# A change to a kernel

A Trainium2 kernel in Tile for eight cores. Each change is traced through the code before it is run; then its result is given, and at the end why.

## The inputs

From the reference program:

~~~python
D_MODEL = 1024
BATCH = 1
SEQ = 512
DEPTH = 1
GRID_W = 64
CTX_LEN = 256
N_MOD = 6
EPS = 1e-6
NEG_INF = -1e30
D_MIX = D_MODEL
NA_HEAD_DIM = 64
D_NA = D_MIX // 2
NA_HEADS = D_NA // NA_HEAD_DIM
NA_WIN_H = 8
NA_WIN_W = 16
RPB_H = 2 * NA_WIN_H - 1
RPB_W = 2 * NA_WIN_W - 1
D_HY = D_MIX // 4
HY_ORDER = 2
HY_SHORT = 3
HY_EMB = 33
HY_FILT = 64
HY_FAST_DECAY = 0.3
HY_SLOW_DECAY = 1.5
HY_TARGET = 1e-2
D_CF = D_MIX - D_NA - D_HY
CF_KERNEL = 31
D_IN = 3 * D_NA + (HY_ORDER + 1) * D_HY + 2 * D_CF
N_EXPERTS = 16
EC_CAPACITY = 2
EXPERT_FF = 2 * D_MODEL
kernel_name = 'hybrid_na_hyena_conformer_ecmoe_dit'
~~~

## The kernel

This version passes the check below. Parts that the changes do not touch are left out, as marked.

~~~python
import math
import numpy as np
from concourse import mybir, bass
BF = mybir.dt.bfloat16
F16 = mybir.dt.float16
F32 = mybir.dt.float32
I32 = mybir.dt.int32
ALU = mybir.AluOpType
AF = mybir.ActivationFunctionType
# ... lines 10 to 16 stand in the diff
        "b_mod": (None, ALLC),
        "na_rpb": (None, ALLC, None, None),
        "expert_w1": (None, ALLC, None, None),
        "expert_w3": (None, ALLC, None, None),
        "expert_w2": (None, ALLC, None, None),
    }
def dbg(nc, name, ap):
    pass
def _consts():
    p = np.arange(128)
    c32 = np.zeros((128, 524), np.float32)
    c32[:, 0:128] = np.eye(128)
    c32[:, 128:256] = (p[:, None] % 64 == p[None, :] % 64)
    c32[:, 256:384] = (p[None, :] == (p[:, None] + 64) % 128)
    c32[:, 384:448] = np.arange(64)[None, :]
    f = np.arange(4)[None, :] * 128 + p[:, None]
    half = np.pi * (f + 0.5) / 1024.0
# ... lines 34 to 47 stand in the diff
    c16[:, 800:832] = 1.0 / 256.0
    c16[:, 832:960] = 1.0
    a = np.arange(512)
    ang = 2 * np.pi * (((2 * a[:, None] + 1) * (2 * a[None, :] + 1)) % 4096) / 4096.0
    cs = np.stack([np.cos(ang), np.sin(ang)]).reshape(2, 4, 128, 512).transpose(2, 0, 1, 3)
    cs = np.ascontiguousarray(cs).astype(np.float16)
    pos = np.arange(512, dtype=np.float32)[:, None]
    t = pos / np.float32(511)
    fb = np.linspace(1e-4, 15, 16, dtype=np.float32)[None, :]
    an = fb * np.float32(2.0 * math.pi) * pos / np.float32(512)
    zt = np.concatenate([t, np.cos(an), -np.sin(an)], axis=1).T.astype(np.float32)
    rate = np.abs(np.linspace(math.log(1e-2) / 1.5, math.log(1e-2) / 0.3, 256, dtype=np.float32))
    dec = np.exp(-t * rate[None, :]).astype(np.float32)
    dec2 = np.stack([dec, dec], 0)
    dec2[1, 0, :] = 0.0
    dec2 = dec2.reshape(2, 4, 128, 8, 32).transpose(3, 2, 1, 0, 4)
    return c32, c16, cs, np.ascontiguousarray(zt), np.ascontiguousarray(dec2).reshape(8 * 128, 256)
def kernel(tc, ins, outs):
    nc = tc.nc
    V, S, T, P, Q = nc.vector, nc.scalar, nc.tensor, nc.gpsimd, nc.sync
    h32, h16, hcs, hzt, hdec = _consts()
    d32 = nc.inline_tensor(h32, name="c32")
    d16 = nc.inline_tensor(h16, name="c16")
    dcs = nc.inline_tensor(hcs, name="cs16")
    dzt = nc.inline_tensor(hzt, name="zt32")
    ddec = nc.inline_tensor(hdec, name="dec32")
    pid = nc.sync.partition_id()
    pers = tc.alloc_tile_pool(name="pers", bufs=1)
    mem = tc.alloc_tile_pool(name="mem", bufs=1)
    psg = tc.alloc_tile_pool(name="psg", bufs=4, space=bass.MemoryType.PSUM)
    psb = tc.alloc_tile_pool(name="psb", bufs=2, space=bass.MemoryType.PSUM)
    K = 1024
    def gps(name):
        return psg.tile([128, 512], F32, name=name, tag="g")
    def gps16(name):
        return psg.tile([128, 1024], F16, name=name, tag="g")
    def ptile(shape, dt, name):
        return pers.tile(shape, dt, name=name)
    def at(kb, shape, dt, name):
        return mem.tile(shape, dt, name=name, offset=int(kb * K))
    def rsqrt(v, y, a, src, scale, eps, iters=2):
        V.tensor_scalar(v, src, scale, eps, op0=ALU.mult, op1=ALU.add)
        V.tensor_scalar(y.bitcast(I32), v.bitcast(I32), 1, None, op0=ALU.logical_shift_right)
        V.tensor_scalar(y.bitcast(I32), y.bitcast(I32), -1.0, 1597463007.0, op0=ALU.mult, op1=ALU.add)
        for _ in range(iters):
            V.tensor_tensor(a, y, y, op=ALU.mult)
            V.scalar_tensor_tensor(a, a, -0.5, v, op0=ALU.mult, op1=ALU.mult)
            V.scalar_tensor_tensor(y, a, 1.5, y, op0=ALU.add, op1=ALU.mult)
        return y
    def rsqrt1(v, y, a, src, scale, eps, iters=2):
        V.tensor_scalar(v, src, scale, eps, op0=ALU.mult, op1=ALU.add)
        V.tensor_scalar(y.bitcast(I32), v.bitcast(I32), 1, None, op0=ALU.logical_shift_right)
        V.tensor_scalar(y.bitcast(I32), y.bitcast(I32), -1.0, 1597463007.0, op0=ALU.mult, op1=ALU.add)
        for _ in range(iters):
            V.scalar_tensor_tensor(a, y, v, y, op0=ALU.mult, op1=ALU.mult)
            V.tensor_scalar(a, a, -0.5, 1.5, op0=ALU.mult, op1=ALU.add)
            V.tensor_tensor(y, a, y, op=ALU.mult)
        return y
    ct = ptile([128, 2, 8], BF, "ct")
    wmod = at(64, [128, 8, 768], BF, "wmod")
    xn = at(76, [128, 6, 1024], BF, "xn")
    win = at(116, [128, 8, 352], BF, "win")
    k16 = ptile([128, 1024], F16, "k16")
    k32 = ptile([128, 524], F32, "k32")
    bmod = ptile([128, 6], BF, "bmod")
    n1g = ptile([128, 8], BF, "n1g")
    n2g = ptile([128, 8], BF, "n2g")
    zt = at(92, [33, 512], F32, "zt")
    f1 = ptile([33, 64], BF, "f1")
    f2 = ptile([64, 64], BF, "f2")
    f3 = ptile([64, 4, 32], BF, "f3")
    fv = ptile([64, 3], BF, "fv")
    dec = at(94, [128, 4, 2, 32], F32, "dec")
    rpb = ptile([31, 15], BF, "rpb")
    hsw = ptile([97, 3, 3, 32], BF, "hsw")
    hyd = ptile([128, 2, 32], BF, "hyd")
    wb = ptile([128, 8, 32], BF, "wb")
    cfb = ptile([128, 1], BF, "cfb")
    lng = ptile([128, 2, 8], BF, "lng")
    dk = ptile([97, 3, 96], BF, "dk")
    csm = at(128, [128, 2, 4, 512], F16, "csm")
    rw = ptile([128, 8, 16], BF, "rw")
    wout = at(136, [128, 8, 1024], BF, "wout")
    xo = ptile([128, 512], BF, "xo")
# ... lines 132 to 142 stand in the diff
    V.memset(warm[:], 0.0)
    glu = at(166, [128, 544], F16, "glu")
    up = at(161, [97, 514], F16, "up")
    V.memset(glu[:], 0.0)
    V.memset(up[0:96, 0:1], 0.0)
    V.memset(up[0:96, 513:514], 0.0)
    V.memset(wb[96:128, 7, :], 0.0)
    P.memset(dk[96:97], 0.0)
    ones128 = ptile([128, 128], F32, "ones128")
    P.memset(ones128[:], 1.0)
# ... lines 153 to 200 stand in the diff
    perm = k32[:, 256:384]
    iota64 = k32[:, 384:448]
    cosw = k32[:, 448:452]
    sinw = k32[:, 452:456]
    tcol = k32[:, 456:460]
    wmask = k32[:, 460:524]
    toks = k16[:, 128:640]
    delta4 = k16[:, 768:800]
# ... lines 209 to 228 stand in the diff
    wo = ins["w_out"][0]
    Q.dma_start(out=wout[0:64], in_=wo[0:512, :].rearrange("(r p) d -> p r d", p=64))
    Q.dma_start(out=wout[64:96], in_=wo[512:768, :].rearrange("(r p) d -> p r d", p=32))
    Q.dma_start(out=wout[96:128], in_=wo[768:1024, :].rearrange("(r p) d -> p r d", p=32))
    w13load(8, 16)
    g1f = ptile([33, 64], F32, "g1f")
    g2f = ptile([64, 64], F32, "g2f")
    g3f = ptile([64, 128], F32, "g3f")
# ... lines 237 to 244 stand in the diff
    csl = ptile([128, 8, 2], F16, "csl")
    V.tensor_scalar(csl[:].rearrange("p k c -> p c k"), cs2[:], 0.5, None, op0=ALU.mult)
# ... lines 247 to 262 stand in the diff
            T.matmul(pm[:, 2 * j:2 * j + 2], wmod[:, k, 128 * j:128 * j + 128], csl[:, k, :], start=(k == 0), stop=(k == 7))
    ml = ptile([128, 6, 2], F32, "ml")
    mall = ptile([128, 8, 12], F32, "mall")
    V.tensor_tensor(ml[:], pm[:, 0:12].rearrange("p (j c) -> p j c", c=2), bmod[:].unsqueeze(2).to_broadcast([128, 6, 2]), op=ALU.add)
    with tc.collective(replica_groups=GROUPS, shared_outs=[mall[:]], sems=1) as cc:
# ... lines 268 to 303 stand in the diff
    pvg = phv[:, 512:1024]
    def ptx(k):
        pt = gps("ptx")
        for t in range(4):
            T.matmul(pt[:, 128 * t:128 * t + 128], xn[:, t, 128 * k:128 * k + 128], dgs[:, t, :], start=True, stop=True)
        if k % 2 == 0:
            S.activation(xt[:, k, 0:512], pt[:], AF.Identity, bias=mod(0)[:, k:k + 1], scale=am[:, 0, k:k + 1])
        else:
            V.tensor_scalar(xt[:, k, 0:512], pt[:], am[:, 0, k:k + 1], mod(0)[:, k:k + 1], op0=ALU.mult, op1=ALU.add)
    def proj(k):
        T.matmul(pha, win[:, k, 0:128], xt[:, k, 0:512], start=(k == 0), stop=(k == 7))
        T.matmul(pvg[0:96, :], win[:, k, 256:352], xt[:, k, 0:512], start=(k == 0), stop=(k == 7))
    for k in range(4):
        ptx(k)
    for k in range(8):
# ... lines 319 to 328 stand in the diff
    cfbf = ptile([128, 1], F32, "cfbf")
# ... lines 330 to 335 stand in the diff
    S.copy(up[0:96, 1:513], pha[0:96, :])
    V.tensor_scalar(sg[cq], sg[cq], 0.5, 0.5, op0=ALU.mult, op1=ALU.add)
    V.tensor_tensor(glu[cq, 12:524], pha[cq, :], sg[cq], op=ALU.mult)
# ... lines 339 to 348 stand in the diff
            k = 2 * k2 + kh
            for t in range(2):
                T.matmul(pt[:, 256 * kh + 128 * t:256 * kh + 128 * t + 128], xn[:, 4 + t, 128 * k:128 * k + 128], dgs[:, 4 + t, :], start=True, stop=True)
        for kh in range(2):
            k = 2 * k2 + kh
            if k2 % 2 == 0:
# ... lines 355 to 390 stand in the diff
    fb = at(154, [128, 4, 2, 64], F32, "fb")
    V.tensor_tensor(fb[:].rearrange("p t d (o c) -> p (t d) o c", o=2),
                    pf3[:].rearrange("p (td o c) -> p td o c", td=8, o=2),
                    dec[:].rearrange("p t d c -> p (t d) c").unsqueeze(2).to_broadcast([128, 8, 2, 32]), op=ALU.mult)
    pvt = gps16("pvt")
    for t in range(6):
        T.transpose(pvt[:, 64 * t:64 * t + 64], vT[:, 128 * t:128 * t + 128], k16[0:64, 0:64])
    vn = at(173.5, [128, 6, 64], F16, "vn")
    S.copy(vn[:].rearrange("p t c -> p (t c)"), pvt[:, 0:384])
    dbg(nc, "qT", qT[:])
    dbg(nc, "kT", kT[:])
    dbg(nc, "vn", vn[:])
    g1b = at(164, [128, 512], F16, "g1b")
    pgbs = []
    for hh in range(2):
        pgb = gps("pgb")
        T.matmul(pgb[:], k16[:, 832:960], dg1[:, 4 * hh:4 * hh + 4, :].rearrange("p a b -> p (a b)"), start=True, stop=True)
        pgbs.append(pgb)
    for hh in range(2):
        S.copy(g1b[64 * hh:64 * hh + 64, :], pgbs[hh][64 * hh:64 * hh + 64, :])
    w13load(16, 32)
    pmf = at(156, [128, 2, 4, 64], F16, "pmf")
    P.tensor_tensor(pmf[:, 0], fb[:, :, 0, :], fb[:, :, 1, :], op=ALU.add)
    V.tensor_tensor(pmf[:, 1], fb[:, :, 0, :], fb[:, :, 1, :], op=ALU.subtract)
# ... lines 415 to 417 left out
    def spec(a):
        pk = gps("pk")
        for ft in range(4):
            for cs in range(2):
                for kt in range(4):
                    T.matmul(pk[:, (cs * 4 + ft) * 64:(cs * 4 + ft) * 64 + 64], csm[:, cs, kt, 128 * ft:128 * ft + 128],
# ... lines 424 to 430 left out
        dst = (krr if a == 0 else kki)[:, :, 0].rearrange("p o f c -> p f o c")
# ... lines 432 to 489 left out
    def hy_c(n):
# ... lines 491 to 498 left out
        V.tensor_tensor(zs[:], pcv[:, 0:128].rearrange("p (t c) -> p t c", t=4), hz["dz"][:], op=ALU.add)
        zo = ptile([128, 4, 32], F32 if n == 0 else F16, f"zo{n}")
        V.tensor_tensor(zo[:], zs[:], un[:, :, 32 * n:32 * n + 32], op=ALU.mult)
        hz["z"] = zo[:]
    def hy_d():
        z = hz["z"]
        pht = gps("pht")
        for t in range(4):
            T.matmul(pht[64:96, 128 * t:128 * t + 128], z[:, t, :], id16, start=True, stop=True)
        S.copy(msrc[64:96].rearrange("p s t -> p (s t)"), pht[64:96, :])
    lnh = ptile([128, 2, 8], F32, "lnh")
    V.tensor_scalar(lnh[cq], lng[cq], 0.5, None, op0=ALU.mult)
    cen = at(185.5, [128, 8, 64], F32, "cen")
    def ln_a():
        pmu = gps("pmu")
        for r in range(8):
            T.matmul(pmu[cq, 0:64], c256[cq], cfin[cq, r, :], start=(r == 0), stop=(r == 7))
        V.tensor_tensor(cen[cq], cfin[cq], pmu[cq, 0:64].unsqueeze(1).to_broadcast([32, 8, 64]), op=ALU.subtract)
        csq = at(187.5, [128, 8, 64], F16, "csq")
        S.activation(csq[cq], cen[cq], AF.Square)
        hz["csq"] = csq
    def ln_b():
        csq = hz["csq"]
        pvr = gps("pvr")
        for r in range(8):
            T.matmul(pvr[cq, 0:64], c256[cq], csq[cq, r, :], start=(r == 0), stop=(r == 7))
        cr = ptile([128, 3, 64], F32, "cr")
        hz["rc"] = rsqrt(cr[cq, 0, :], cr[cq, 1, :], cr[cq, 2, :], pvr[cq, 0:64], 1.0, 1e-6)
    def ln_c():
        P.tensor_tensor(cen[cq], cen[cq], hz["rc"].unsqueeze(1).to_broadcast([32, 8, 64]), op=ALU.mult)
        P.tensor_tensor(cen[cq], cen[cq], lnh[cq, 0, :].unsqueeze(2).to_broadcast([32, 8, 64]), op=ALU.mult)
        P.tensor_tensor(cen[cq], cen[cq], lnh[cq, 1, :].unsqueeze(2).to_broadcast([32, 8, 64]), op=ALU.add)
        cth2 = at(179, [128, 8, 64], F16, "cth2")
        S.activation(cth2[cq], cen[cq], AF.Tanh)
        V.scalar_tensor_tensor(mixr[cq], cth2[cq], 1.0, cen[cq], op0=ALU.add, op1=ALU.mult)
    hz["z"] = un[:, :, 64:96]
# ... lines 535 to 540 stand in the diff
    dbg(nc, "kki", kki[:])
    att_b(0)
    hy_b(0)
    att_a(2)
    att_c(0)
    att_b(1)
# ... lines 547 to 556 left out
    hy_d()
    att_b(3)
    ln_c()
    att_c(3)
    dbg(nc, "msrc", msrc[:])
    with tc.collective(replica_groups=GROUPS, shared_outs=[mixr[0:96]], sems=1) as cc:
# ... lines 563 to 578 stand in the diff
    dg2 = at(154, [128, 8, 128], F16, "dg2")
    g2b = at(157, [128, 1024], F16, "g2b")
    P.tensor_tensor(dg2[:], id16.unsqueeze(1).to_broadcast([128, 8, 128]), mod(5).unsqueeze(2).to_broadcast([128, 8, 128]), op=ALU.mult)
    pgbs = []
    for hh in range(2):
        pgb = gps("pgb2")
        T.matmul(pgb[:], k16[:, 832:960], dg2[:, 4 * hh:4 * hh + 4, :].rearrange("p a b -> p (a b)"), start=True, stop=True)
        pgbs.append(pgb)
    for hh in range(2):
        S.copy(g2b[:, 512 * hh:512 * hh + 512], pgbs[hh][:])
    dbg(nc, "mixr", mixr[:])
    pxo = gps("pxo")
    for r in range(8):
        for hh in range(2):
            T.matmul(pxo[64 * hh:64 * hh + 64, :], mixr[:, r, :], wout[:, r, 512 * hh:512 * hh + 512], start=(r == 0), stop=(r == 7))
    x2 = at(152, [128, 512], F32, "x2")
    V.tensor_tensor(x2[:], pxo[:], g1b[:], op=ALU.mult)
    V.tensor_tensor(x2[:], x2[:], xo[:], op=ALU.add)
    dbg(nc, "x2", x2[:])
    jk3 = at(161, [128, 512], F32, "jk3")
    s2 = ptile([128, 1], F32, "s2")
    S.activation(jk3[:], x2[:], AF.Square, accum_out=s2[:])
    px2 = gps("px2")
    for c in range(4):
        T.transpose(px2[:, 128 * c:128 * c + 128], x2[:, 128 * c:128 * c + 128], id32)
    pst = gps("pst")
    T.matmul(pst[:, 0:1], m2, s2[:], start=True, stop=True)
    x2t = at(159, [128, 4, 128], F32, "x2t")
    S.copy(x2t[:].rearrange("p a b -> p (a b)"), px2[:])
    r2 = ptile([128, 3], F32, "r2")
# ... lines 609 to 685 stand in the diff
            for mi in range(2):
                for f in range(2):
                    o = (2 * mi + f) * 64
                    for k in range(8):
                        T.matmul(pf[:, o:o + 64], w13[e, fc, mi][:, k, 128 * f:128 * f + 128], xe[:, k, e, :], start=(k == 0), stop=(k == 7))
            sl_ = at(182.5 + 0.5 * (fc % 2), [128, 128], F32, f"sl{fc % 2}")
            S.activation(sl_[:], pf[:, 0:128], AF.Silu)
# ... lines 693 to 701 stand in the diff
    ffn1(0, 0, 3)
    gather(1)
# ... lines 704 to 724 stand in the diff
        inc = cc.remote_dma_broadcast_einops(gmat[:], gsrc[:], remote_sem=recv, rearrange="R P S F -> S P R F")
        cc.wait_inc(recv, inc, acquire=[gmat[:]])
    ffn1(1, 0, 8)
    xf = at(154, [128, 512], F32, "xf")
    ss3 = ptile([128, 2], F32, "ss3")
    epsb = ptile([128, 1], F32, "epsb")
# ... lines 731 to 733 left out
    def py_mm(q, hf):
        if hf == 0:
            hz["py"] = gps("py")
        py = hz["py"]
        for fk in range(8 * hf, 8 * hf + 8):
            for e in range(2):
                T.matmul(py[64 * e:64 * e + 64, 0:256], hT[:, e, fk, :], w2t[q, e, hf][:, fk % 8, :], start=(fk == 0), stop=(fk == 15))
    def y_send(q):
        yq = at(183.5 + 0.5 * (q % 2), [128, 256], BF, f"yq{q % 2}")
        V.scalar_tensor_tensor(yq[:], hz["py"][:, 0:256], gate[:], g2b[:, 256 * q:256 * q + 256], op0=ALU.mult, op1=ALU.mult)
        yall = at(136 + 4 * q, [128, 8, 256], BF, f"yall{q}")
        with tc.collective(replica_groups=GROUPS, shared_outs=[yall[:]], sems=1) as cc:
            (recv,) = cc.sems
            inc = cc.remote_dma_broadcast_einops(yall[:], yq[:], remote_sem=recv, repeat="R p f -> S p R f")
            cc.wait_inc(recv, inc, acquire=[yall[:]])
        yalls[q] = yall
    def combine(q):
        pc = gps("pc")
        hs = slice(64 * (q // 2), 64 * (q // 2) + 64)
        for r in range(8):
            T.matmul(pc[hs, 0:256], gmat[:, r, :], yalls[q][:, r, :], start=(r == 0), stop=(r == 7))
# ... lines 755 to 766 stand in the diff
    T.matmul(pst2[:, 0:1], m2, ss3[:, 1:2], start=False, stop=True)
    r3 = ptile([128, 2], F32, "r3")
    S.activation(r3[:, 0:1], pst2[:, 0:1], AF.Sqrt, scale=1.0 / 1024, bias=epsb[:])
    V.reciprocal(r3[:, 1:2], r3[:, 0:1])
    fo = at(184.5, [128, 512], BF, "fo")
    V.scalar_tensor_tensor(fo[:], xf[:], r3[:, 1:2], fng[:], op0=ALU.mult, op1=ALU.mult)
    fall = at(128, [128, 8, 512], BF, "fall")
    with tc.collective(replica_groups=GROUPS, shared_outs=[fall[:]], sems=1) as cc:
        (recv,) = cc.sems
        inc = cc.remote_dma_broadcast_einops(fall[:], fo[:], remote_sem=recv, repeat="R p f -> S p R f")
        cc.wait_inc(recv, inc, acquire=[fall[:]])
    for hh in range(2):
        Q.dma_start(out=outs[0][0].rearrange("(r t) d -> t r d", t=64)[:, :, 512 * hh:512 * hh + 512], in_=fall[64 * hh:64 * hh + 64])
# ... lines 780 to 782 left out
~~~

## The check

Each version is built for the chip and then run in the instruction-level simulator with its race detector on. The run must end, and the outputs must be finite and agree with the reference within bounds. A version can fail by a data race, a semaphore race, a deadlock, NaN or inf, wrong values, a read of memory that it has not written, or a refusal by the build. The simulator fills memory that was never written with NaN and refuses most reads of bytes that still belong to an earlier tile. Tile gives a tile its slot at its first write; tiles of one tag take their slots in the order in which the code first writes them, while other ready work may be reordered; a deadlock over slots is found when the kernel is built.

## Change 1, to the kernel above

~~~diff
--- before.py
+++ after.py
@@ -10,7 +10,7 @@
 AX = mybir.AxisListType
 GROUPS = [list(range(8))]
 ALLC = ("core_a", "core_b", "hbm")
-PI_LO = 3.1415925
+SIN_IN = 0.9999996
 def input_shard_spec():
     return {
         "w_mod": (None, None, ALLC),
@@ -34,14 +34,15 @@
     c32[:, 448:452] = np.cos(half) / 512.0
     c32[:, 452:456] = np.sin(half) / 512.0
     j = np.arange(4)[None, :]
-    c32[:, 456:460] = (2 * j + (p[:, None] // 64)) * 64 + p[:, None] % 64
+    c32[:, 456:460] = (p[:, None] // 16) * 64 + j * 16 + p[:, None] % 16
     col = np.arange(64)
     c0 = np.clip(col - 8, 0, 48)
     ok = (col[None, :] >= c0[:, None]) & (col[None, :] < c0[:, None] + 16)
     c32[:, 460:524] = np.where(ok, 0.0, -1e30)[p % 64]
     c16 = np.zeros((128, 1024), np.float16)
     c16[:, 0:128] = np.eye(128)
-    c16[:, 128:640] = np.arange(512)[None, :]
+    n = np.arange(512)
+    c16[:, 128:640] = ((n % 128) // 16 * 64 + n // 128 * 16 + n % 16)[None, :]
     for jj in range(31):
         c16[jj, 640 + 78 - jj] = 1.0
     c16[:, 768:800] = (p[:, None] % 32 == np.arange(32)[None, :])
@@ -132,11 +133,12 @@
     fng = ptile([128, 512], BF, "fng")
     cq = slice(96, 128)
     fl = []
-    def front(eng, out, in_, pace=4):
+    def front(eng, out, in_, big=False):
         i = eng.dma_start(out=out, in_=in_)
-        if pace and len(fl) >= pace:
-            tc.add_manual_dep(i.ins, fl[-pace].ins.name, mybir.DependencyInfo(mybir.DependencyClass.Sync, mybir.DependencyReason.DATA), reason="pace")
-        fl.append(i)
+        if big:
+            if len(fl) >= 3:
+                tc.add_manual_dep(i.ins, fl[-3].ins.name, mybir.DependencyInfo(mybir.DependencyClass.Sync, mybir.DependencyReason.DATA), reason="pace")
+            fl.append(i)
     man = tc.manual_schedule()
     man.__enter__()
     warm = ptile([128, 1], F32, "warm")
@@ -153,48 +155,55 @@
     P.memset(up[96:97, :], 1.0)
     cth = ptile([128, 2, 8], F32, "cth")
     S.activation(cth[:, 0, 0:1], warm[:], AF.Tanh)
-    front(Q, ct[:, 0, :], ins["c"][0].rearrange("(k p) -> p k", p=128), 0)
-    front(Q, ct[:, 1, :], ins["c_ctx"][:].rearrange("(k p) -> p k", p=128), 0)
+    front(Q, ct[:, 0, :], ins["c"][0].rearrange("(k p) -> p k", p=128))
+    front(Q, ct[:, 1, :], ins["c_ctx"][:].rearrange("(k p) -> p k", p=128))
     wms = ins["w_mod"][0].rearrange("(k p) f -> p k f", p=128)
     for hh in range(4):
-        front(Q, wmod[:, 2 * hh:2 * hh + 2, :], wms[:, 2 * hh:2 * hh + 2, :], 0)
+        Q.dma_start(out=wmod[:, 2 * hh:2 * hh + 2, :], in_=wms[:, 2 * hh:2 * hh + 2, :])
     S.dma_start(out=k16[:], in_=d16[:, :])
     S.dma_start(out=zt[:], in_=dzt[:, :])
     S.dma_start(out=f1[:], in_=ins["hy_filt_w1"][0])
     S.dma_start(out=fv[:, 0:1], in_=ins["hy_filt_b1"][0].unsqueeze(1))
     S.dma_start(out=fv[:, 1:2], in_=ins["hy_filt_freq"][0].unsqueeze(1))
+    S.dma_start(out=rpb[:], in_=ins["na_rpb"][0, 0].rearrange("a b -> b a"))
     S.dma_start(out=bmod[:], in_=ins["b_mod"][0].rearrange("(j p) -> p j", p=128))
-    front(Q, xn[:, 0, :], ins["x"][0, 0:128, :])
-    front(Q, f2[:], ins["hy_filt_w2"][0], 0)
-    front(Q, xn[:, 1, :], ins["x"][0, 128:256, :])
-    front(Q, fv[:, 2:3], ins["hy_filt_b2"][0].unsqueeze(1), 0)
-    front(Q, xn[:, 2, :], ins["x"][0, 256:384, :])
-    front(Q, rpb[:], ins["na_rpb"][0, 0].rearrange("a b -> b a"), 0)
-    front(Q, xn[:, 3, :], ins["x"][0, 384:512, :])
-    front(Q, n1g[:], ins["norm1_g"][0].rearrange("(k p) -> p k", p=128), 0)
+    front(Q, xn[:, 0, :], ins["x"][0, 0:128, :], True)
+    front(Q, f2[:], ins["hy_filt_w2"][0])
+    front(Q, xn[:, 1, :], ins["x"][0, 128:256, :], True)
+    front(Q, fv[:, 2:3], ins["hy_filt_b2"][0].unsqueeze(1))
+    front(Q, xn[:, 2, :], ins["x"][0, 256:384, :], True)
+    front(Q, xn[:, 3, :], ins["x"][0, 384:512, :], True)
+    front(Q, n1g[:], ins["norm1_g"][0].rearrange("(k p) -> p k", p=128))
+    wsrc = ins["w_in"][0].rearrange("(k p) f -> p k f", p=128)
+    wcols = [(0, 32, 32, 1536), (32, 32, 32, 1792), (64, 32, 32, 2048), (96, 32, 32, 2304), (320, 32, 32, 2560),
+             (256, 64, 64, 1024), (128, 64, 64, 0), (192, 64, 64, 512)]
+    for dst, w, mul, base in wcols[0:6]:
+        front(Q, win[:, :, dst:dst + w], wsrc[:, :, bass.ds(pid * mul + base, w)], True)
     for t in range(2):
-        front(Q, xn[:, 4 + t, :], ins["ctx"][0, t * 128:(t + 1) * 128, :])
-    wsrc = ins["w_in"][0].rearrange("(k p) f -> p k f", p=128)
-    for dst, w, mul, base in [(0, 32, 32, 1536), (32, 32, 32, 1792), (64, 32, 32, 2048), (96, 32, 32, 2304), (320, 32, 32, 2560),
-                              (256, 64, 64, 1024), (128, 64, 64, 0), (192, 64, 64, 512)]:
-        front(Q, win[:, :, dst:dst + w], wsrc[:, :, bass.ds(pid * mul + base, w)])
-    front(Q, k32[:], d32[:, :])
-    front(Q, f3[:], ins["hy_filt_w3"][0].rearrange("p (g c) -> p g c", g=4)[:, :, bass.ds(pid * 32, 32)], 0)
-    front(Q, dec[:].rearrange("p a b c -> p (a b c)"), ddec[bass.ds(pid * 128, 128), :], 0)
-    front(Q, csm[:], dcs[:, :, :, :])
-    front(Q, hsw[0:96], ins["hy_short_w"][0].rearrange("k (g c) -> k g c", g=3)[:, :, bass.ds(pid * 32, 32)].partition_broadcast(96), 0)
-    front(Q, dk[96:97, 1, :].rearrange("p (g c) -> p g c", g=3), ins["hy_short_b"].rearrange("o (g c) -> o g c", g=3)[:, :, bass.ds(pid * 32, 32)], 0)
+        front(Q, xn[:, 4 + t, :], ins["ctx"][0, t * 128:(t + 1) * 128, :], True)
+    for dst, w, mul, base in wcols[6:8]:
+        front(Q, win[:, :, dst:dst + w], wsrc[:, :, bass.ds(pid * mul + base, w)], True)
+    front(Q, k32[:], d32[:, :], True)
     cfw = ins["cf_dw_w"][0]
+    tiny = [(hsw[0:96], ins["hy_short_w"][0].rearrange("k (g c) -> k g c", g=3)[:, :, bass.ds(pid * 32, 32)].partition_broadcast(96)),
+            (dk[96:97, 1, :].rearrange("p (g c) -> p g c", g=3), ins["hy_short_b"].rearrange("o (g c) -> o g c", g=3)[:, :, bass.ds(pid * 32, 32)])]
     for s in range(4):
-        src = cfw[0:28, :].rearrange("(m s) c -> s m c", s=4)[s]
-        front(Q, wb[32 * s:32 * s + 32, 0:7, :], src[:, bass.ds(pid * 32, 32)].partition_broadcast(32), 0)
+        wsl = cfw[0:28, :].rearrange("(m s) c -> s m c", s=4)[s]
+        tiny.append((wb[32 * s:32 * s + 32, 0:7, :], wsl[:, bass.ds(pid * 32, 32)].partition_broadcast(32)))
         if s < 3:
-            front(Q, wb[32 * s:32 * s + 32, 7:8, :], cfw[28 + s:29 + s, bass.ds(pid * 32, 32)].partition_broadcast(32), 0)
-    front(Q, cfb[cq, :], ins["cf_dw_b"][0, bass.ds(pid * 32, 32)].unsqueeze(1), 0)
-    front(Q, hyd[:], ins["hy_bias_d"][0][:, bass.ds(pid * 32, 32)].partition_broadcast(128), 0)
-    front(Q, n2g[:], ins["norm2_g"][0].rearrange("(k p) -> p k", p=128), 0)
-    front(Q, lng[cq, 0, :], ins["cf_ln_g"][0].rearrange("(r p) -> p r", p=32), 0)
-    front(Q, lng[cq, 1, :], ins["cf_ln_b"][0].rearrange("(r p) -> p r", p=32), 0)
+            tiny.append((wb[32 * s:32 * s + 32, 7:8, :], cfw[28 + s:29 + s, bass.ds(pid * 32, 32)].partition_broadcast(32)))
+    tiny.append((cfb[cq, :], ins["cf_dw_b"][0, bass.ds(pid * 32, 32)].unsqueeze(1)))
+    tiny.append((f3[:], ins["hy_filt_w3"][0].rearrange("p (g c) -> p g c", g=4)[:, :, bass.ds(pid * 32, 32)]))
+    tiny.append((dec[:].rearrange("p a b c -> p (a b c)"), ddec[bass.ds(pid * 128, 128), :]))
+    tiny.append((hyd[:], ins["hy_bias_d"][0][:, bass.ds(pid * 32, 32)].partition_broadcast(128)))
+    tiny.append((lng[cq, 0, :], ins["cf_ln_g"][0].rearrange("(r p) -> p r", p=32)))
+    tiny.append((lng[cq, 1, :], ins["cf_ln_b"][0].rearrange("(r p) -> p r", p=32)))
+    tiny.append((rw[:], ins["router_w"][0].rearrange("(k p) e -> p k e", p=128)))
+    tiny.append((n2g[:], ins["norm2_g"][0].rearrange("(k p) -> p k", p=128)))
+    def tinies(n):
+        for _ in range(n):
+            if tiny:
+                front(Q, *tiny.pop(0))
     id16 = k16[:, 0:128]
     id32 = k32[:, 0:128]
     m2 = k32[:, 128:256]
@@ -209,20 +218,25 @@
     c256 = k16[:, 800:832]
     prev = []
     def wload(name, src):
-        n = len(prev)
+        n = len(prev) // 2
         w = at(4 * (n % 32), [128, 8, 256], BF, name)
-        i = Q.dma_start(out=w[:], in_=src)
-        if n >= 3:
-            tc.add_manual_dep(i.ins, prev[-3].ins.name, mybir.DependencyInfo(mybir.DependencyClass.Sync, mybir.DependencyReason.DATA), reason="pace")
-        prev.append(i)
+        for hf in range(2):
+            i = Q.dma_start(out=w[:, 4 * hf:4 * hf + 4, :], in_=src[:, 4 * hf:4 * hf + 4, :])
+            last = prev[-4] if len(prev) >= 4 else fl[len(prev) - 4]
+            tc.add_manual_dep(i.ins, last.ins.name, mybir.DependencyInfo(mybir.DependencyClass.Sync, mybir.DependencyReason.DATA), reason="pace")
+            prev.append(i)
         return w
     w13 = {}
     order13 = [(e, fc, mi) for e in range(2) for fc in range(8) for mi in range(2)]
     def w13load(lo, hi):
         for e, fc, mi in order13[lo:hi]:
             w13[e, fc, mi] = wload(f"w13_{e}_{fc}_{mi}", ins[("expert_w1", "expert_w3")[mi]][0, e].rearrange("(k p) f -> p k f", p=128)[:, :, 256 * fc:256 * fc + 256])
-    w13load(0, 8)
-    Q.dma_start(out=rw[:], in_=ins["router_w"][0].rearrange("(k p) e -> p k e", p=128))
+    for i in range(4):
+        tinies(3)
+        front(Q, csm[:, i // 2, 2 * (i % 2):2 * (i % 2) + 2, :], dcs[:, i // 2, 2 * (i % 2):2 * (i % 2) + 2, :], True)
+    for i in range(8):
+        w13load(i, i + 1)
+        tinies(2)
     for hh in range(2):
         Q.dma_start(out=xo[64 * hh:64 * hh + 64, :], in_=ins["x"][0, bass.ds(pid * 64, 64), 512 * hh:512 * hh + 512])
         Q.dma_start(out=fng[64 * hh:64 * hh + 64, :], in_=ins["final_norm_g"][512 * hh:512 * hh + 512].partition_broadcast(64))
@@ -237,8 +251,6 @@
     gv = ptile([64, 3], F32, "gv")
     P.tensor_copy(g1f[:], f1[:])
     P.tensor_copy(gv[:, 0:2], fv[:, 0:2])
-    P.tensor_copy(g2f[:], f2[:])
-    P.tensor_copy(gv[:, 2:3], fv[:, 2:3])
     S.activation(cth[:], ct[:], AF.Tanh, scale=0.5)
     cs2 = ptile([128, 2, 8], F32, "cs2")
     V.scalar_tensor_tensor(cs2[:], cth[:], 1.0, ct[:], op0=ALU.add, op1=ALU.mult)
@@ -247,16 +259,13 @@
     arg = at(96, [64, 512], F32, "arg")
     kk = at(98, [64, 512], F32, "kk")
     hs1 = at(100, [64, 512], F32, "hs1")
-    def sin_layer(ps_in, bcol):
-        V.tensor_scalar(arg[:], ps_in, gv[:, bcol:bcol + 1], gv[:, 1:2], op0=ALU.add, op1=ALU.mult)
-        V.tensor_scalar(kk[:], arg[:], 1.0 / (2 * math.pi), 12582912.0, op0=ALU.mult, op1=ALU.add)
-        V.tensor_scalar(kk[:], kk[:], -12582912.0, -2 * math.pi, op0=ALU.add, op1=ALU.mult)
-        V.tensor_tensor(arg[:], arg[:], kk[:], op=ALU.add)
-        V.tensor_scalar(arg[:], arg[:], PI_LO, -PI_LO, op0=ALU.min, op1=ALU.max)
+    def sin_layer(E):
+        E.tensor_scalar(kk[:], arg[:], 1.0 / (2 * math.pi), 12582912.0, op0=ALU.mult, op1=ALU.add)
+        E.tensor_scalar(kk[:], kk[:], -12582912.0, -2 * math.pi, op0=ALU.add, op1=ALU.mult)
+        E.tensor_tensor(arg[:], arg[:], kk[:], op=ALU.add)
     pf1 = gps("pf1")
     T.matmul(pf1[0:64, :], g1f[:], zt[:], start=True, stop=True)
-    sin_layer(pf1[0:64, :], 0)
-    S.activation(hs1[:], arg[:], AF.Sin)
+    V.tensor_scalar(arg[:], pf1[0:64, :], gv[:, 0:1], gv[:, 1:2], op0=ALU.add, op1=ALU.mult)
     pm = gps("pm")
     for j in range(6):
         for k in range(8):
@@ -268,36 +277,40 @@
         (recv,) = cc.sems
         inc = cc.remote_dma_broadcast_einops(mall[:], ml[:].rearrange("p j c -> p (j c)"), remote_sem=recv, repeat="R p f -> S p R f")
         cc.wait_inc(recv, inc, acquire=[mall[:]])
+    sin_layer(V)
+    S.activation(hs1[:], arg[:], AF.Sin, scale=SIN_IN)
     mm = mall[:].rearrange("p r (j c) -> p (r j) c", c=2)
     def mod(i, c=0):
         return mm[:, 8 * i:8 * i + 8, c]
     dbg(nc, "mall", mall[:])
-    pf2 = gps("pf2")
-    T.matmul(pf2[0:64, :], g2f[:], hs1[:], start=True, stop=True)
     pb = psb.tile([128, 64, 16], F32, name="pbias", tag="b")
     for cp in range(64):
         s0 = 640 + 63 - cp
         T.matmul(pb[0:64, cp, 0:15], k16[0:31, s0:s0 + 64], rpb[:], start=True, stop=True)
         T.matmul(pb[64:128, cp, 0:15], k16[0:31, s0:s0 + 64], rpb[:], start=True, stop=True)
+    pf2 = gps("pf2")
+    T.matmul(pf2[0:64, :], g2f[:], hs1[:], start=True, stop=True)
     ssq = ptile([128, 6], F32, "ssq")
     jk = at(88, [128, 1024], F16, "jk")
     jk2 = at(90, [128, 1024], F16, "jk2")
     rv = ptile([128, 3, 6], F32, "rv")
     dgs = at(124, [128, 6, 128], F16, "dgs")
-    S.activation(jk[:], xn[:, 0, :], AF.Square, accum_out=ssq[:, 0:1])
-    V.scalar_tensor_tensor(jk2[:], xn[:, 1, :], 1.0, xn[:, 1, :], op0=ALU.mult, op1=ALU.mult, accum_out=ssq[:, 1:2])
-    sin_layer(pf2[0:64, :], 2)
-    S.activation(jk[:], xn[:, 2, :], AF.Square, accum_out=ssq[:, 2:3])
-    S.activation(hs1[:], arg[:], AF.Sin)
-    S.activation(jk[:], xn[:, 3, :], AF.Square, accum_out=ssq[:, 3:4])
-    V.scalar_tensor_tensor(jk2[:], xn[:, 4, :], 1.0, xn[:, 4, :], op0=ALU.mult, op1=ALU.mult, accum_out=ssq[:, 4:5])
-    S.activation(jk[:], xn[:, 5, :], AF.Square, accum_out=ssq[:, 5:6])
-    rsqrt(rv[:, 0, :], rv[:, 1, :], rv[:, 2, :], ssq[:], 1.0 / 1024, 1e-6)
-    for t in range(6):
+    P.tensor_copy(g2f[:], f2[:])
+    P.tensor_tensor(gv[:, 2:3], fv[:, 2:3], gv[:, 1:2], op=ALU.mult)
+    for t in range(4):
+        S.activation(jk[:], xn[:, t, :], AF.Square, accum_out=ssq[:, t:t + 1])
+    rsqrt(rv[:, 0, 0:4], rv[:, 1, 0:4], rv[:, 2, 0:4], ssq[:, 0:4], 1.0 / 1024, 1e-6)
+    for t in range(4):
         V.tensor_scalar(dgs[:, t, :], id16, rv[:, 1, t:t + 1], None, op0=ALU.mult)
     am = ptile([128, 3, 8], F32, "am")
     V.scalar_tensor_tensor(am[:, 0, :], mod(1), 1.0, n1g[:], op0=ALU.add, op1=ALU.mult)
     V.scalar_tensor_tensor(am[:, 1, :], mod(1, 1), 1.0, n1g[:], op0=ALU.add, op1=ALU.mult)
+    S.activation(arg[:], pf2[0:64, :], AF.Identity, bias=gv[:, 2:3], scale=gv[:, 1:2])
+    sin_layer(P)
+    w2b = at(152, [128, 16, 64], BF, "w2b")
+    for hh in range(2):
+        sl = slice(64 * hh, 64 * hh + 64)
+        S.copy(w2b[sl, hh:hh + 15, :], pb[sl, :, 0:15].rearrange("p c d -> p d c"))
     xt = at(102, [128, 8, 768], F16, "xt")
     phv = psb.tile([128, 1024], F32, name="phv", tag="b")
     pha = phv[:, 0:512]
@@ -319,10 +332,14 @@
         proj(k)
         if k + 4 < 8:
             ptx(k + 4)
+    S.activation(jk[:], xn[:, 4, :], AF.Square, accum_out=ssq[:, 4:5])
+    V.scalar_tensor_tensor(jk2[:], xn[:, 5, :], 1.0, xn[:, 5, :], op0=ALU.mult, op1=ALU.mult, accum_out=ssq[:, 5:6])
     pqk = gps("pqk")
     for k in range(8):
         T.matmul(pqk[:], win[:, k, 128:256], xt[:, k, 0:512], start=(k == 0), stop=(k == 7))
     P.tensor_tensor(dk[0:96], hsw[0:96].rearrange("p k g c -> p k (g c)"), k16[0:96, 0:96].unsqueeze(1).to_broadcast([96, 3, 96]), op=ALU.mult)
+    msk = ptile([128, 64], BF, "msk")
+    P.tensor_copy(msk[:], wmask)
     cfl = ptile([128, 8, 32], BF, "cfl")
     P.tensor_tensor(cfl[:], wb[:], delta4.unsqueeze(1).to_broadcast([128, 8, 32]), op=ALU.mult)
     P.tensor_copy(g3f[:], f3[:].rearrange("p a b -> p (a b)"))
@@ -330,6 +347,7 @@
     P.tensor_copy(cfbf[cq], cfb[cq])
     dg1 = at(126, [128, 8, 128], F16, "dg1")
     P.tensor_tensor(dg1[:], id16.unsqueeze(1).to_broadcast([128, 8, 128]), mod(2).unsqueeze(2).to_broadcast([128, 8, 128]), op=ALU.mult)
+    S.activation(hs1[:], arg[:], AF.Sin, scale=SIN_IN)
     sg = at(122, [128, 512], F32, "sg")
     vT = at(172, [64, 768], F16, "vT")
     S.activation(sg[cq], pvg[64:96, :], AF.Tanh, scale=0.5)
@@ -339,10 +357,32 @@
     for s in range(3):
         V.tensor_copy(glu[32 * s:32 * s + 32, 15 - s:527 - s], glu[cq, 12:524])
     S.copy(vT[:, 0:512], pvg[0:64, :])
+    rsqrt(rv[:, 0, 4:6], rv[:, 1, 4:6], rv[:, 2, 4:6], ssq[:, 4:6], 1.0 / 1024, 1e-6)
+    for t in range(4, 6):
+        V.tensor_scalar(dgs[:, t, :], id16, rv[:, 1, t:t + 1], None, op0=ALU.mult)
     qT = at(168.5, [64, 512], F16, "qT")
     kT = at(170, [64, 768], F16, "kT")
     V.tensor_scalar(qT[:], pqk[0:64, :], 0.125, None, op0=ALU.mult)
     S.copy(kT[:, 0:512], pqk[64:128, :])
+    pu = gps("pu")
+    for t in range(4):
+        for k in range(3):
+            T.matmul(pu[:, 96 * t:96 * t + 96], up[:, 128 * t + k:128 * t + k + 128], dk[:, k, :], start=(k == 0), stop=(k == 2))
+    un = at(162.5, [128, 4, 96], F32, "un")
+    S.copy(un[:].rearrange("p t c -> p (t c)"), pu[:, 0:384])
+    dbg(nc, "un", un[:])
+    pcf = gps("pcf")
+    for m in range(8):
+        T.matmul(pcf[cq, :], cfl[:, m, :], glu[:, 4 * m:4 * m + 512], start=(m == 0), stop=(m == 7))
+    msrc = at(180, [128, 8, 64], F16, "msrc")
+    mixr = ptile([128, 8, 64], F16, "mixr")
+    cfin = at(181, [128, 8, 64], F16, "cfin")
+    S.activation(msrc[cq].rearrange("p s t -> p (s t)"), pcf[cq, :], AF.Identity, bias=cfbf[cq, 0:1])
+    with tc.collective(replica_groups=GROUPS, shared_outs=[cfin[cq]], sems=1) as cc:
+        (recv,) = cc.sems
+        inc = cc.remote_dma_broadcast_einops(cfin[cq], msrc[cq], remote_sem=recv, rearrange="R P S F -> S P R F")
+        cc.wait_inc(recv, inc, acquire=[cfin[cq]])
+    dbg(nc, "cfin", cfin[cq])
     for k2 in range(4):
         pt = gps("ptc")
         for kh in range(2):
@@ -355,36 +395,11 @@
                 S.activation(xt[:, k, 512:768], pt[:, 256 * kh:256 * kh + 256], AF.Identity, bias=mod(0, 1)[:, k:k + 1], scale=am[:, 1, k:k + 1])
             else:
                 V.tensor_scalar(xt[:, k, 512:768], pt[:, 256 * kh:256 * kh + 256], am[:, 1, k:k + 1], mod(0, 1)[:, k:k + 1], op0=ALU.mult, op1=ALU.add)
-    pu = gps("pu")
-    for t in range(4):
-        for k in range(3):
-            T.matmul(pu[:, 96 * t:96 * t + 96], up[:, 128 * t + k:128 * t + k + 128], dk[:, k, :], start=(k == 0), stop=(k == 2))
-    un = at(162.5, [128, 4, 96], F32, "un")
-    S.copy(un[:].rearrange("p t c -> p (t c)"), pu[:, 0:384])
-    dbg(nc, "un", un[:])
     pkv = gps("pkv")
     for k in range(8):
         T.matmul(pkv[:, 0:256], win[:, k, 192:320], xt[:, k, 512:768], start=(k == 0), stop=(k == 7))
     S.copy(kT[:, 512:768], pkv[0:64, 0:256])
     V.tensor_copy(vT[:, 512:768], pkv[64:128, 0:256])
-    pcf = gps("pcf")
-    for m in range(8):
-        T.matmul(pcf[cq, :], cfl[:, m, :], glu[:, 4 * m:4 * m + 512], start=(m == 0), stop=(m == 7))
-    msrc = at(180, [128, 8, 64], F16, "msrc")
-    mixr = ptile([128, 8, 64], F16, "mixr")
-    cfin = at(181, [128, 8, 64], F16, "cfin")
-    w2b = at(152, [128, 16, 64], BF, "w2b")
-    msk = ptile([128, 64], BF, "msk")
-    P.tensor_copy(msk[:], wmask)
-    for hh in range(2):
-        sl = slice(64 * hh, 64 * hh + 64)
-        S.copy(w2b[sl, hh:hh + 15, :], pb[sl, :, 0:15].rearrange("p c d -> p d c"))
-    S.activation(msrc[cq].rearrange("p s t -> p (s t)"), pcf[cq, :], AF.Identity, bias=cfbf[cq, 0:1])
-    with tc.collective(replica_groups=GROUPS, shared_outs=[cfin[cq]], sems=1) as cc:
-        (recv,) = cc.sems
-        inc = cc.remote_dma_broadcast_einops(cfin[cq], msrc[cq], remote_sem=recv, rearrange="R P S F -> S P R F")
-        cc.wait_inc(recv, inc, acquire=[cfin[cq]])
-    dbg(nc, "cfin", cfin[cq])
     pf3 = gps("pf3")
     for t in range(4):
         T.matmul(pf3[:, 128 * t:128 * t + 128], hs1[:, 128 * t:128 * t + 128], g3f[:], start=True, stop=True)
@@ -535,6 +550,16 @@
     hy_a(0)
     att_a(0)
     spec(0)
+    V.scalar_tensor_tensor(am[:, 2, :], mod(4), 1.0, n2g[:], op0=ALU.add, op1=ALU.mult)
+    rwf = ptile([128, 8, 16], F32, "rwf")
+    reff = ptile([128, 8, 16], F32, "reff")
+    lb = ptile([64, 16], F32, "lb")
+    P.tensor_copy(rwf[:], rw[:])
+    P.tensor_tensor(reff[:], rwf[:], am[:, 2, :].unsqueeze(2).to_broadcast([128, 8, 16]), op=ALU.mult)
+    plb = gps("plb")
+    for k in range(8):
+        T.matmul(plb[0:64, 0:16], mod(3)[:, k:k + 1].to_broadcast([128, 64]), rwf[:, k, :], start=(k == 0), stop=(k == 7))
+    V.tensor_copy(lb[:], plb[0:64, 0:16])
     att_a(1)
     spec(1)
     dbg(nc, "krr", krr[:])
@@ -563,16 +588,6 @@
         (recv,) = cc.sems
         inc = cc.remote_dma_broadcast_einops(mixr[0:96], msrc[0:96], remote_sem=recv, rearrange="R P S F -> S P R F")
         cc.wait_inc(recv, inc, acquire=[mixr[0:96]])
-    V.scalar_tensor_tensor(am[:, 2, :], mod(4), 1.0, n2g[:], op0=ALU.add, op1=ALU.mult)
-    rwf = ptile([128, 8, 16], F32, "rwf")
-    reff = ptile([128, 8, 16], F32, "reff")
-    lb = ptile([128, 16], F32, "lb")
-    P.tensor_copy(rwf[:], rw[:])
-    P.tensor_tensor(reff[:], rwf[:], am[:, 2, :].unsqueeze(2).to_broadcast([128, 8, 16]), op=ALU.mult)
-    plb = gps("plb")
-    for k in range(8):
-        T.matmul(plb[:, 0:16], mod(3)[:, k:k + 1].to_broadcast([128, 128]), rwf[:, k, :], start=(k == 0), stop=(k == 7))
-    V.tensor_copy(lb[:], plb[:, 0:16])
     tie = at(168.5, [128, 4, 512], BF, "tie")
     for j in range(4):
         V.tensor_scalar(tie[:, j, :], toks, tcol[:, j:j + 1], -2e-38, op0=ALU.is_lt, op1=ALU.mult)
@@ -609,77 +624,64 @@
     rs2 = rsqrt1(r2[:, 0:1], r2[:, 1:2], r2[:, 2:3], pst[:, 0:1], 1.0 / 1024, 1e-6)
     xh2 = at(156, [128, 512], F16, "xh2")
     V.tensor_scalar(xh2[:], x2[:], rs2, None, op0=ALU.mult)
-    xhall = at(128, [128, 8, 512], F16, "xhall")
+    xhall = at(128, [128, 4, 2, 512], F16, "xhall")
     pl = gps("pl")
     for hh in range(2):
         for c in range(4):
-            for d in range(2):
-                T.matmul(pl[64 * d:64 * d + 64, 0:16], x2t[:, c, 64 * hh:64 * hh + 64], reff[:, 4 * hh + c, :], start=(hh == 0 and c == 0), stop=(hh == 1 and c == 3))
-    lg = ptile([128, 16], F32, "lg")
-    V.scalar_tensor_tensor(lg[:], pl[:, 0:16], rs2, lb[:], op0=ALU.mult, op1=ALU.add)
-    sm = ptile([128, 4], F32, "sm")
+            T.matmul(pl[0:64, 0:16], x2t[:, c, 64 * hh:64 * hh + 64], reff[:, 4 * hh + c, :], start=(hh == 0 and c == 0), stop=(hh == 1 and c == 3))
+    lg = ptile([64, 16], F32, "lg")
+    V.scalar_tensor_tensor(lg[:], pl[0:64, 0:16], rs2[0:64], lb[:], op0=ALU.mult, op1=ALU.add)
+    sm = ptile([64, 4], F32, "sm")
     V.reduce_max(sm[:, 0:1], lg[:], axis=AX.X, negate=True)
-    ex = ptile([128, 16], F32, "ex")
+    ex = ptile([64, 16], F32, "ex")
     S.activation(ex[:], lg[:], AF.Exp, bias=sm[:, 0:1], accum_out=sm[:, 2:3])
     V.reciprocal(sm[:, 3:4], sm[:, 2:3])
-    aff = ptile([128, 8, 2], F32, "aff")
+    aff = ptile([64, 8, 2], F32, "aff")
     V.tensor_scalar(aff[:].rearrange("p r e -> p (r e)"), ex[:], sm[:, 3:4], None, op0=ALU.mult)
     dbg(nc, "aff", aff[0:64].rearrange("p r e -> p (r e)"))
-    cola = ptile([128, 8, 2], F32, "cola")
+    cola = ptile([128, 4, 2], F32, "cola")
     with tc.collective(replica_groups=GROUPS, shared_outs=[cola[:]], sems=1) as cc:
         (recv,) = cc.sems
-        inc = cc.remote_dma_broadcast_einops(cola[:], aff[:], remote_sem=recv, rearrange="R P S F -> S P R F")
+        inc = cc.remote_dma_broadcast_einops(cola[:], aff[:], remote_sem=recv, rearrange="R (q t) S e -> S (R t) q e", sizes={"q": 4, "t": 16})
         cc.wait_inc(recv, inc, acquire=[cola[:]])
     with tc.collective(replica_groups=GROUPS, shared_outs=[xhall[:]], sems=1) as cc:
         (recv,) = cc.sems
-        inc = cc.remote_dma_broadcast_einops(xhall[:], xh2[:], remote_sem=recv, repeat="R p f -> S p R f")
+        inc = 0
+        for g in range(2):
+            inc += cc.remote_dma_broadcast_einops(xhall[:, :, g, :], xh2[64 * g:64 * g + 64, :], remote_sem=recv, repeat="R (q t) f -> S (R t) q f", sizes={"q": 4, "t": 16})
         cc.wait_inc(recv, inc, acquire=[xhall[:]])
-    da = at(136, [64, 2, 8, 64], F32, "da")
+    da = at(136, [128, 2, 4, 128], F32, "da")
     rows = []
     for e in range(2):
-        V.tensor_tensor(da[:, e], k32[0:64, 0:64].unsqueeze(1).to_broadcast([64, 8, 64]), cola[0:64, :, e].unsqueeze(2).to_broadcast([64, 8, 64]), op=ALU.mult)
+        V.tensor_tensor(da[:, e], id32.unsqueeze(1).to_broadcast([128, 4, 128]), cola[:, :, e].unsqueeze(2).to_broadcast([128, 4, 128]), op=ALU.mult)
         prw = gps("prw")
-        T.matmul(prw[:], ones128[0:64, :], da[:, e].rearrange("p a b -> p (a b)"), start=True, stop=True)
+        T.matmul(prw[:], ones128[:], da[:, e].rearrange("p a b -> p (a b)"), start=True, stop=True)
         rows.append(prw)
-    colp = ptile([128, 4, 2], F32, "colp")
-    cola4 = cola[:].rearrange("p (j r) e -> p j r e", r=2)
-    V.tensor_copy(colp[0:64], cola4[0:64, :, 0, :])
-    V.tensor_copy(colp[64:128], cola4[64:128, :, 1, :])
-    hl = ptile([64, 2, 8, 2], F16, "hl")
-    ce = cola[0:64].rearrange("p r e -> p e r")
-    V.tensor_copy(hl[:, :, :, 0], ce)
-    V.tensor_tensor(hl[:, :, :, 1], ce, hl[:, :, :, 0], op=ALU.subtract)
+    hl = ptile([128, 2, 4, 2], F16, "hl")
+    ce = cola[:].rearrange("p q e -> p e q")
     rank = ptile([128, 2, 4], F32, "rank")
-    rkf = ptile([128, 2, 4, 2], F32, "rkf")
-    oh = at(172.5, [128, 2, 8, 64], F16, "oh")
+    oh = at(172.5, [128, 2, 4, 64], F16, "oh")
     cmp = at(174.5, [128, 512], F32, "cmp")
     xe = at(166, [128, 8, 2, 64], F16, "xe")
     hT = at(176.5, [128, 2, 16, 64], BF, "hT")
     def ranks(e):
         for j in range(4):
-            V.scalar_tensor_tensor(cmp[:], rows[e][:], colp[:, j, e:e + 1], tie[:, j, :],
+            V.scalar_tensor_tensor(cmp[:], rows[e][:], cola[:, j, e:e + 1], tie[:, j, :],
                                    op0=ALU.subtract, op1=ALU.is_gt, accum_out=rank[:, e, j:j + 1])
-        prk = gps("prk")
-        T.matmul(prk[:, 0:4], perm, rank[:, e, :], start=True, stop=True)
-        V.tensor_copy(rkf[0:64, e, :, 0], rank[0:64, e, :])
-        V.tensor_copy(rkf[64:128, e, :, 1], rank[64:128, e, :])
-        V.tensor_copy(rkf[0:64, e, :, 1], prk[0:64, 0:4])
-        V.tensor_copy(rkf[64:128, e, :, 0], prk[64:128, 0:4])
-        V.tensor_tensor(oh[:, e], iota64.unsqueeze(1).to_broadcast([128, 8, 64]), rkf[:, e].rearrange("p j r -> p (j r)").unsqueeze(2).to_broadcast([128, 8, 64]), op=ALU.is_equal)
+        V.tensor_tensor(oh[:, e], iota64.unsqueeze(1).to_broadcast([128, 4, 64]), rank[:, e, :].unsqueeze(2).to_broadcast([128, 4, 64]), op=ALU.is_equal)
     def gather(e):
         pgx = [gps("pgx0"), gps("pgx1")]
+        for g in range(2):
+            for c in range(4):
+                for q in range(4):
+                    T.matmul(pgx[g][:, 64 * c:64 * c + 64], xhall[:, q, g, 128 * c:128 * c + 128], oh[:, e, q, :], start=(q == 0), stop=(q == 3))
         for c in range(4):
-            for r in range(8):
-                for hh in range(2):
-                    sl = slice(64 * hh, 64 * hh + 64)
-                    T.matmul(pgx[hh][:, 64 * c:64 * c + 64], xhall[sl, r, 128 * c:128 * c + 128], oh[sl, e, r, :], start=(r == 0), stop=(r == 7))
-        for c in range(4):
-            for hh in range(2):
-                k = 4 * hh + c
-                if hh == 1 and e == 1:
-                    V.tensor_scalar(xe[:, k, e, :], pgx[hh][:, 64 * c:64 * c + 64], am[:, 2, k:k + 1], mod(3)[:, k:k + 1], op0=ALU.mult, op1=ALU.add)
+            for g in range(2):
+                k = 4 * g + c
+                if g == 1:
+                    V.tensor_scalar(xe[:, k, e, :], pgx[g][:, 64 * c:64 * c + 64], am[:, 2, k:k + 1], mod(3)[:, k:k + 1], op0=ALU.mult, op1=ALU.add)
                 else:
-                    S.activation(xe[:, k, e, :], pgx[hh][:, 64 * c:64 * c + 64], AF.Identity, bias=mod(3)[:, k:k + 1], scale=am[:, 2, k:k + 1])
+                    S.activation(xe[:, k, e, :], pgx[g][:, 64 * c:64 * c + 64], AF.Identity, bias=mod(3)[:, k:k + 1], scale=am[:, 2, k:k + 1])
     def ffn1(e, lo, hi):
         for fc in range(lo, hi):
             pf = gps("pf")
@@ -693,9 +695,8 @@
             V.tensor_tensor(hT[:, e, 2 * fc:2 * fc + 2, :].rearrange("p a b -> p (a b)"), sl_[:], pf[:, 128:256], op=ALU.mult)
     w2t = {}
     def w2load(q):
-        for hf in range(2):
-            for e in range(2):
-                w2t[q, e, hf] = wload(f"w2_{q}_{e}_{hf}", ins["expert_w2"][0, e].rearrange("(k p) d -> p k d", p=128)[:, 8 * hf:8 * hf + 8, 256 * q:256 * q + 256])
+        for hf, e in ((0, 0), (0, 1), (1, 0), (1, 1)):
+            w2t[q, e, hf] = wload(f"w2_{q}_{e}_{hf}", ins["expert_w2"][0, e].rearrange("(k p) d -> p k d", p=128)[:, 8 * hf:8 * hf + 8, 256 * q:256 * q + 256])
     ranks(0)
     gather(0)
     ranks(1)
@@ -704,21 +705,25 @@
     ffn1(0, 3, 8)
     for q in range(4):
         w2load(q)
+    V.tensor_copy(hl[:, :, :, 0], ce)
+    V.tensor_tensor(hl[:, :, :, 1], ce, hl[:, :, :, 0], op=ALU.subtract)
     pgt = gps("pgt")
     poh = gps16("poh")
     for e in range(2):
-        for r in range(8):
-            T.matmul(pgt[64 * e:64 * e + 64, 0:2], oh[0:64, e, r, :], hl[:, e, r, :], start=(r == 0), stop=(r == 7))
+        for q in range(4):
+            T.matmul(pgt[64 * e:64 * e + 64, 0:2], oh[:, e, q, :], hl[:, e, q, :], start=(q == 0), stop=(q == 3))
     for e in range(2):
-        for r in range(8):
-            T.transpose(poh[64 * e:64 * e + 64, 64 * r:64 * r + 64], oh[0:64, e, r, :], k16[0:64, 0:64])
+        for q in range(4):
+            T.transpose(poh[64 * e:64 * e + 64, 128 * q:128 * q + 128], oh[:, e, q, :], id16)
     gts = ptile([128, 2], F32, "gts")
     V.tensor_copy(gts[:], pgt[:, 0:2])
     gate = ptile([128, 1], F32, "gate")
     V.tensor_tensor(gate[:], gts[:, 0:1], gts[:, 1:2], op=ALU.add)
     dbg(nc, "gate", gate[:])
     gsrc = at(180.5, [128, 8, 64], F16, "gsrc")
-    S.copy(gsrc[:].rearrange("p a b -> p (a b)"), poh[:, 0:512])
+    for e in range(2):
+        es = slice(64 * e, 64 * e + 64)
+        S.copy(gsrc[es].rearrange("p r (q t) -> p r q t", q=4), poh[es, 0:512].rearrange("p (q r t) -> p r q t", q=4, r=8))
     gmat = at(181.5, [128, 8, 64], F16, "gmat")
     with tc.collective(replica_groups=GROUPS, shared_outs=[gmat[:]], sems=1) as cc:
         (recv,) = cc.sems
@@ -755,12 +760,21 @@
         cs_ = slice(256 * (q % 2), 256 * (q % 2) + 256)
         V.tensor_tensor(xf[hs, cs_], pc[hs, 0:256], x2[hs, cs_], op=ALU.add)
         S.activation(jk3[hs, cs_], xf[hs, cs_], AF.Square, accum_out=ss3[hs, q % 2:q % 2 + 1])
-    for q in range(4):
-        py_mm(q, 0)
-        if q > 0:
-            combine(q - 1)
-        py_mm(q, 1)
-        y_send(q)
+    py_mm(0, 0)
+    py_mm(0, 1)
+    y_send(0)
+    py_mm(1, 0)
+    py_mm(1, 1)
+    y_send(1)
+    py_mm(2, 0)
+    py_mm(2, 1)
+    y_send(2)
+    combine(0)
+    py_mm(3, 0)
+    combine(1)
+    py_mm(3, 1)
+    y_send(3)
+    combine(2)
     combine(3)
     pst2 = gps("pst2")
     T.matmul(pst2[:, 0:1], m2, ss3[:, 0:1], start=True, stop=False)
~~~

### Trace

1. The hunks, in order.
   - Constants: `PI_LO` goes and `SIN_IN` comes. `tcol` (c32 456:460) and `toks` (c16 128:640) are renumbered.
   - `front` takes `big` in place of `pace`, and `fl` holds only big loads.
   - Input loads are reordered, with a list `tiny` and a function `tinies(n)`. `rpb` moves to the scalar queue.
   - `wload` issues two half loads, paced through `prev[-4]` or `fl`. `csm` loads in four parts.
   - `P.tensor_copy(g2f[:], f2[:])` and the copy into `gv[:, 2:3]` leave their early place.
   - `sin_layer(E)` loses the clamp and its first line. `hs1` is written with `scale=SIN_IN`.
   - The `pf2` matmul moves behind the `pb` loop. The `g2f` copy and a product into `gv[:, 2:3]` are added after it. Statistics are split 4 + 2, and `w2b` moves up.
   - `pu`, `un`, `pcf` and the `cfin` collective move ahead of the context projection. `msk` moves up, and the second `AF.Sin` comes later.
   - Router precompute moves up; `lb` becomes 64 rows.
   - `xhall`, `cola`, `da`, `hl`, `oh`, `rank` go to 128 rows by 4 blocks; `colp`, `rkf`, `prk` go.
   - `w2load` is reworded; `hl` is written later; `poh`/`gsrc` are re-laid.
   - The tail calls of `py_mm`, `y_send` and `combine` are reordered.

2. Token numbering. `tcol` gives (p//16)*64 + j*16 + p%16. `toks` at column n = 128q + p gives p//16*64 + q*16 + p%16. Partition p = 17, block 2: 64 + 32 + 1 = 97 by both. The collective pattern `"R (q t) S e -> S (R t) q e"` puts core 1, row 33 (q = 2, t = 1) at partition 17, block 2, which is token 64 + 33 = 97. The three agree.

3. Small loads. `tiny` holds hsw and dk (2), four plus three wb entries (9), cfb (10), f3, dec, hyd (13), two lng (15), rw and n2g (17). The calls ask for 4 × 3 + 8 × 2 = 28, and `if tiny:` guards the empty list. All 17 are issued.

4. Pacing. In `wload`, `len(prev)` of 0, 1, 2, 3 picks `fl[-4]`, `fl[-3]`, `fl[-2]`, `fl[-1]`; from 4 on it picks `prev[-4]`. Each edge points to an earlier DMA, so no cycle comes from here. `n = len(prev) // 2` is taken before either half is appended, so weights 0, 1, 2 take 0, 4, 8 KiB. Both halves write the full 8 blocks between them.

5. First sine layer. The chain is `T.matmul(pf1[0:64, :], g1f[:], zt[:])`, the V affine into `arg`, `sin_layer(V)`, then `S.activation(hs1[:], arg[:], AF.Sin, scale=SIN_IN)`. `g1f` is written by the kept `P.tensor_copy(g1f[:], f1[:])` and `gv[:, 0:2]` by the kept copy; both stand earlier. After reduction |arg| is about π at most, and 3.1415927 × 0.9999996 is about 3.1415914, so the clamp has a scale in its place. The Trainium skill does not give the input range of Sin; nothing printed fails here.

6. Second sine layer, operand by operand. The reading line is `T.matmul(pf2[0:64, :], g2f[:], hs1[:], start=True, stop=True)`, right after the `pb` loop. Who writes `g2f` before it? It is made by `g2f = ptile([64, 64], F32, "g2f")`, which writes nothing. Its former writer is deleted: the hunk after `P.tensor_copy(gv[:, 0:2], fv[:, 0:2])` removes `P.tensor_copy(g2f[:], f2[:])`. The new copy stands after the matmul, past the declarations of `ssq`, `jk`, `jk2`, `rv` and `dgs`.

7. Is there any other writer of `g2f`? The DMA is `front(Q, f2[:], ins["hy_filt_w2"][0])`; it fills `f2`, a bf16 tile of another name, so it does not help. Lines between the `ones128` memset and this matmul are fully printed by the diff and kernel together, apart from unchanged lines already shown; none names `g2f`.

8. Can scheduling put the copy first? The region is inside `man = tc.manual_schedule()`, and dependences come from the traced order of accesses in any case. The matmul reads `g2f`, then the copy writes it. That is a write-after-read edge: the copy on P must wait for the matmul on T, never the reverse. So the order matmul, then copy is forced. The matmul takes as its stationary operand 64 partitions × 256 bytes that no instruction has written. `pers` is a one-buffer pool with a separate tag per name, so no earlier tile of that tag supplied values.

9. What follows? The simulator fills unwritten memory with NaN and the check counts a read of such bytes. If the read were let through, `pf2` would be NaN, then `arg`, `hs1` and `pf3`. The read itself comes earlier than any NaN output.

10. The companion move: `P.tensor_tensor(gv[:, 2:3], fv[:, 2:3], gv[:, 1:2], op=ALU.mult)` also comes late, but its reader `S.activation(arg[:], pf2[0:64, :], AF.Identity, bias=gv[:, 2:3], scale=gv[:, 1:2])` comes later still. Value: freq·x + b2·freq, which equals (x + b2)·freq. This one is sound. `sin_layer(P)` touches only `arg` and `kk`, both SBUF, so the rule that GpSimd has no PSUM access is kept.

11. `hs1` reuse: the first layer's `hs1` is read by the `pf2` matmul, the second Sin overwrites it after `arg` is reduced on P, and `pf3` reads it later. The order in the text is right.

12. Statistics. `ssq[:, 0:4]` is written by four ScalarE squares before the first `rsqrt`; columns 4 and 5 before the second. `dgs` 4 and 5 are written before the `ptc` matmuls. Closed.

13. Router. `lb`, `lg`, `ex`, `aff` are 64 rows and `pl[0:64, 0:16]` is the only PSUM read. `rs2[0:64]` is inside `r2`. `am[:, 2, :]` and `rwf` are written before `plb`. `cola` is written in full by 8 senders × 16 rows in 4 blocks.

14. Gather. `xhall` is [128, 4, 2, 512] F16, 8 KiB at 128, as before. The two broadcasts, g = 0 and 1, add into `inc`, and one wait takes the sum on `recv`. Each `pgx[g]` column group runs q = 0..3 with start at 0 and stop at 3, one group after another on its columns, so no open group is cleared.

15. Gate and return matrix. `poh` column 128q + 16r + t goes to `gsrc[r, 16q + t]` through `"p (q r t) -> p r q t"`. q = 2, r = 1, t = 1: column 273 to row 1, token 33, which matches step 2. `hl` is written before `pgt` reads it.

16. Tail. `y_send(0)`, `(1)`, `(2)` precede `combine(0)`, and `y_send(3)` precedes `combine(3)`. `hz["py"]` is replaced only by the next `py_mm(q, 0)`, after the send of q - 1. Closed.

17. Weighing. One fault stands: the `pf2` matmul reads `g2f` before its only writer, on every schedule, since the traced order makes the copy wait for the matmul. No other step left an open finding. The forecast is a read of memory never written, with NaN in the filter as the consequence if the read were not refused.

Verdict before the run: it reads memory that it has not written, or goes out of bounds (chance of passing: 3 in 100).

### Result

The version read memory that it had not written, or went out of bounds.

~~~text
concourse.bass_interp.WorkerFailure: Worker process crashed during simulation: 1 (exit code 1), 2 (exit code 1), 3 (exit code 1), 4 (exit code 1), 5 (exit code 1), 6 (exit code 1), 7 (exit code 1), 8 (exit code 1)
Worker 1 raised RuntimeError: Attempt to read data for sbuf tensor g2f_259 (id: 55) accessed memory that's uninitialized
(The other workers' errors are in this exception's `raised`, and on stderr.)
~~~

## Trying a fix

Step 6 of the trace found this fault. The message's tensor `g2f_259` is the tile `g2f`, which the `pf2` matmul reads unwritten on all eight workers. The repair has to supply the cast of `f2` before that matmul, keeping the matmul behind the `pb` loop.

~~~diff
--- before.py
+++ after.py
@@ -289,4 +289,5 @@
         T.matmul(pb[0:64, cp, 0:15], k16[0:31, s0:s0 + 64], rpb[:], start=True, stop=True)
         T.matmul(pb[64:128, cp, 0:15], k16[0:31, s0:s0 + 64], rpb[:], start=True, stop=True)
+    P.tensor_copy(g2f[:], f2[:])
     pf2 = gps("pf2")
     T.matmul(pf2[0:64, :], g2f[:], hs1[:], start=True, stop=True)
@@ -296,5 +297,4 @@
     rv = ptile([128, 3, 6], F32, "rv")
     dgs = at(124, [128, 6, 128], F16, "dgs")
-    P.tensor_copy(g2f[:], f2[:])
     P.tensor_tensor(gv[:, 2:3], fv[:, 2:3], gv[:, 1:2], op=ALU.mult)
     for t in range(4):
~~~

The copy now fills all of `g2f` before the matmul in traced order, so the matmul waits for it, and the copy waits for the earlier load of `f2`. No tile or PSUM slot is added. The remaining risk is a fault that the crash hid: the re-laid collectives, the slots around `plb` beside left-out code, or the sine range without its clamp. Counts and layouts of the printed parts agree, so a pass is likely. Chance of passing: 86 in 100.

The patched version passed the check.

The run confirms that filling `g2f` before the `pf2` matmul removes the refused read, and no second fault showed; the patched version was not run on a chip. The patch cures the fault and gives up only the copy's late place. The copy could also stand beside the kept `P.tensor_copy(g1f[:], f1[:])`.

## Why change 1 failed

Tile takes dependences from the order in which the code makes the accesses, so a write that stands after a read waits for it and cannot supply its operand. That the copy stands after the matmul is read from the code; the refusal is in the message. Before the change the cast stood ahead of its reader. A chip would be harmed too, by the code: the filter weights would be whatever SBUF held (not run).

The trace in hindsight. Steps 6 to 8 decided it, and their finding holds. Only the words "none names `g2f`" in step 7 go too far: the declaration `g2f = ptile([64, 64], F32, "g2f")` lies in that range, but it writes nothing, as step 6 says. Step 9 is confirmed: the read was refused before any NaN could reach an output.

Step 1 wrongly lists `rank` among the tiles that change layout: `rank = ptile([128, 2, 4], F32, "rank")` is an unchanged line of the diff, and nothing turns on it. Step 3 is right: the list holds 17 entries, and the calls ask for 28. Step 13 is false in one clause: `pl[0:64, 0:16]` is not the only PSUM read there, since `V.tensor_copy(lb[:], plb[0:64, 0:16])` reads PSUM as well; both reads stay within the 64 rows that their matmuls write, so nothing turns on it.

Step 10 is borne out: the patched version leaves the `gv[:, 2:3]` product in its late place and passes. Step 5 left the range of Sin open; the patched version keeps `scale=SIN_IN`, so the simulator accepts it, which settles nothing about the chip. The trace named no second fault, and the run showed none.

To carry over. When a change moves a copy that fills a tile, or moves that tile's reader, check in the new text that the copy still stands before the first read; Tile orders a later write after the read and does not bring it forward.
